# A change to a kernel

A Trainium2 kernel in raw Bass. Each change is traced through the code before it is run; then its result is given, and at the end why.

## The inputs

From the reference program:

~~~python
D_MODEL = 1024
BATCH = 1
SEQ = 256
DEPTH = 2
GRID_W = 64
CTX_LEN = 256
N_EVEN = (DEPTH + 1) // 2
N_ODD = DEPTH // 2
HEAD_DIM = 64
ATTN_HEADS = 8
KV_HEADS = 2
GQA_GROUP = ATTN_HEADS // KV_HEADS
WINDOW = 128
ATTN_BLOCK = 128
ROPE_BASE = 10000.0
GMLP_GROUPS = 8
GMLP_DIM = 64
CHUNK = 128
Q_W = ATTN_HEADS * HEAD_DIM
KV_W = KV_HEADS * HEAD_DIM
A_W = GMLP_GROUPS * GMLP_DIM
IN_W = Q_W + 2 * KV_W + 2 * A_W
MIX_W = Q_W + A_W
POOL_WINDOWS = (2, 4, 8, 16)
POOL_GROUPS = 4
POOL_DIM = D_MODEL // POOL_GROUPS
PEER_HEADS = 8
PEER_NKEYS = 128
PEER_EXPERTS = PEER_NKEYS * PEER_NKEYS
PEER_TOPK = 16
PEER_DKEY = 256
PEER_DHALF = PEER_DKEY // 2
PEER_BLOCK = 128
N_MOD = 6
EPS = 1e-6
N_HEADS = D_MODEL // HEAD_DIM
SB_HEADS = N_HEADS // 4
DIL_HEADS = N_HEADS - SB_HEADS
DIL_PATTERNS = ((128, 1), (512, 4), (2048, 16))
DIL_GROUP_HEADS = DIL_HEADS // len(DIL_PATTERNS)
OUT_WIDTH = (SB_HEADS + DIL_GROUP_HEADS) * HEAD_DIM
BLOCK = 128
N_BUCKETS = 32
D_FF = 2816
def setup_inputs(seed=0):
    out = dict(first_inputs(seed))
    for name, value in second_inputs(seed + 1).items():
        if name != "x":
            out[name + "_2"] = value
    return out
def setup_inputs(seed=0):
    import zlib
    import numpy as np
    out = dict(_drawn_inputs(seed))
    spreads = {}
    factors = {'norm1_g': 3.052,
     'attn_sink': 64.0,
     'gmlp_b_s': 4.895,
     'pool_scale': 5.198,
     'attn_q_norm_2': 8.0,
     'attn_k_norm_2': 8.0,
     'rw_w1_2': 8.0,
     'rw_w2_2': 8.0,
     'rw_a0_2': 2.88,
     'rw_a1_2': 3.211,
     'rw_a2_2': 3.201,
     'rw_kk_2': 28.752,
     'rw_lnx_b_2': 23.297,
     'rw_lnx_g_2': 2.943}
    for name, (base, spread) in spreads.items():
        noise = np.random.default_rng([zlib.crc32(name.encode()), seed]).standard_normal(out[name].shape)
        drawn = base * np.exp(spread * noise) if base else spread * noise
        out[name] = __import__('jax').numpy.asarray(drawn.astype(out[name].dtype))
    for name, factor in factors.items():
        out[name] = (out[name] * factor).astype(out[name].dtype)
    return out
~~~

## The kernel

This version passes the check below. Parts that the changes do not touch are left out, as marked.

~~~python
import numpy as np
import concourse.bass as bass
from concourse import mybir
F32 = mybir.dt.float32
U32 = mybir.dt.uint32
F32R = mybir.dt.float32r
ALU = mybir.AluOpType
ACT = mybir.ActivationFunctionType
AX = mybir.AxisListType.X
P = 128
SEQ = 256
NT = SEQ // P
# ... lines 13 to 17 left out
HD = 64
# ... lines 19 to 29 left out
BLK = 256
# ... lines 31 to 34 left out
RH = 16
C = 32
CH = P // C
# ... lines 38 to 82 left out
    half = N_BUCKETS // 2
# ... lines 84 to 98 left out
        self.sem, self.n = nc.alloc_semaphore(name), 0
    def up(self, ins, by=1):
        ins.then_inc(self.sem, by)
        self.n += by
        return self.n
class Kit:
    def __init__(self, nc, dram):
        self.nc, self.dram, self.counts, self.taken = nc, dram, {}, 0
        self.bank = [nc.alloc_psum_tensor(f"bank{i}", [P, 512], F32) for i in range(8)]
        self.step = {e: Count(nc, f"{e}_step") for e in ("dve", "act", "pool")}
# ... lines 109 to 115 left out
    def dve(self, ins):
        self.nc.vector.wait_ge(self.step["dve"].sem, self.step["dve"].up(ins))
    def act(self, ins):
        self.nc.scalar.wait_ge(self.step["act"].sem, self.step["act"].up(ins))
    def roots(self, act, jobs):
        ready, made = self.count("variance_ready"), self.count("root_made")
        for i, (dst, src) in enumerate(jobs):
# ... lines 123 to 128 left out
    def load(self, eng, dst, src, slow=False):
# ... lines 130 to 133 left out
        self.ring = nc.alloc_sbuf_tensor("weight_ring", [P, SLOTS, 2048], F32)
        self.landed = [nc.alloc_semaphore(f"block_landed{i}") for i in range(SLOTS)]
        self.multiplied = nc.alloc_semaphore("block_multiplied")
# ... lines 137 to 208 left out
def transpose_tokens_split(kit, src, hi, lo, kc=KD):
    jobs = []
    for T in range(NT):
# ... lines 212 to 215 left out
def transpose_tokens(kit, src, dstT, kc=KD):
    jobs = []
    for T in range(NT):
# ... lines 219 to 222 left out
def norm(kit, x, gain, shift, out, load=(), scale=None, ahead=None):
# ... lines 224 to 255 left out
def norm_split(kit, x, gain, scale, shift, out, hi, lo, g_row=None):
# ... lines 257 to 262 left out
    bank = lambda j: kit.bank[j][:, :].rearrange("p (n t) -> p n t", n=4)
# ... lines 264 to 306 left out
def linear_split(kit, src, nblocks, transposed, evacuate, on_dve=False, slots=2, extra=None, extra_evacuate=None,
# ... lines 308 to 313 left out
    with kit.sb("x_high", [P, KD, SEQ], F32R) as x_hi, kit.sb("x_low", [P, KD, SEQ], F32R) as x_lo, \
# ... lines 315 to 320 left out
        with nc.Block() as block:
# ... lines 322 to 339 left out
            def _(pe):
                for b in range(nblocks):
# ... lines 342 to 355 left out
                    for half in range(2):
                        o = kit.bank[b % 4][:, half * BLK:(half + 1) * BLK]
                        cols = slice(half * P, (half + 1) * P)
# ... lines 359 to 402 left out
def add_gated(kit, x, tmp, gate):
    nc = kit.nc
    def evacuate(b, bank):
        cols = slice(b * BLK, (b + 1) * BLK)
# ... lines 407 to 410 left out
def copy_out(kit, dst):
    def evacuate(b, bank):
        return kit.nc.scalar.copy(dst[:, :, b * BLK:(b + 1) * BLK], bank)
    return evacuate
class ModRows:
    def __init__(self, kit, dram):
        self.kit, self.dram = kit, dram
# ... lines 418 to 422 left out
        self.at = {"multiply": 0, "add": 0, "fetch": 0, "store": 0}
# ... lines 424 to 427 left out
    def stored_at(self, vector):
        assert self.vectors.index(vector) < self.at["store"]
        return 16 * self.at["store"]
# ... lines 431 to 437 left out
    def multiply(self, pe, n):
        for b in range(self.at["multiply"], self.at["multiply"] + n):
# ... lines 440 to 445 left out
        self.at["multiply"] += n
    def add(self, dve, n):
        for b in range(self.at["add"], self.at["add"] + n):
# ... lines 449 to 454 left out
        self.at["add"] += n
# ... lines 456 to 461 left out
    def store(self, sp, v):
        l, which = self.vectors[v]
# ... lines 464 to 466 left out
        self.at["store"] += 1
    def fetch(self, sp, n):
        for b in range(self.at["fetch"], self.at["fetch"] + n):
# ... lines 470 to 474 left out
        self.at["fetch"] += n
    def finish(self, sp):
        for v in range(self.at["store"], len(self.vectors)):
            self.store(sp, v)
def opening(kit, dram, rows, bias, xc, hcT, x_hi, x_lo):
# ... lines 480 to 490 left out
    with kit.sb("ss", [P, 3, 2 * NT]) as ss, kit.sb("junk", [P, D]) as junk, \
            kit.sb("first_rows", [P, 2, BLK]) as part, kit.sb("columns", [P, 5 * KD]) as cols, kit.sb("c_silu", [P, 2, KD]) as cs, \
# ... lines 493 to 498 left out
        def _(sp):
            cols_in.up(sp.dma_start(cols[:], dram["columns"]), 16)
# ... lines 501 to 508 left out
            for dst, _, src in bias:
                rows.biased.up(sp.dma_start(dst, src), 16)
            W.issue(sp, nb + SLOTS)
        @block.tensor
        def _(pe):
# ... lines 514 to 518 left out
            def column(v):
                pe.wait_ge(copied.sem, v + 1)
                pe.wait_ge(consts_in.sem, 16)
                for i in range(2):
                    mm = nc.tensor.matmul(kit.bank[6][:, 16 * v + 8 * i:16 * v + 8 * i + 8], part[:, v, i * P:(i + 1) * P],
# ... lines 524 to 547 left out
        def _(act):
            act.wait_ge(cols_in.sem, 16)
            siluced.up(nc.scalar.activation(cs[:].rearrange("p v k -> p (v k)"), cols[:, 0:2 * KD], ACT.Silu))
# ... lines 551 to 555 left out
            for j in range(4, 8):
                i, k = jobs[j]
                act.wait_ge(turned.sem, t0 + j + 1)
                out_c.up(nc.scalar.copy(hcT[:, k:k + 4, (i - NT) * P:(i - NT + 1) * P],
                                        kit.bank[j % 4][:, :].rearrange("p (n t) -> p n t", n=4)))
            for k in range(KD):
                act.wait_ge(shaped.sem, k + 1)
                high.up(nc.scalar.copy(x_hi[:, k, :], hT[:, k, :]))
# ... lines 564 to 567 left out
        def _(dve):
# ... lines 569 to 578 left out
            def part_copy(v):
                dve.wait_ge(multiplied, MOD_CHUNKS * (v + 1))
                copied.up(nc.vector.tensor_copy(part[:, v, :], kit.bank[4 + v][:, 0:BLK]))
# ... lines 582 to 599 left out
            for i in range(2):
                src = kit.bank[6][:, 0:32].rearrange("p (a i j v) -> p a i j v", a=2, i=2, j=4)[:, :, i]
                bias_col = cols[:, 2 * KD:4 * KD].rearrange("p (a j i) -> p a j i", a=2, i=2)[:, :, :, i]
# ... lines 603 to 605 left out
            kit.dve(nc.vector.scalar_tensor_tensor(out=gains[:], in0=sc[:, 1], scalar=1.0,
                                                   in1=cols[:, 4 * KD:5 * KD].unsqueeze(2).to_broadcast([P, KD, 2]),
# ... lines 608 to 618 left out
def attend(kit, units, PT, cat_bank, probs_of, values_of):
# ... lines 620 to 649 left out
    def act_side(act):
        for j, (u, a, cs, last) in enumerate(jobs):
# ... lines 652 to 654 left out
            copied.up(nc.scalar.copy(PT[:, j % 4, 0:len(cs), :], kit.bank[j % 4][:, 0:len(cs) * P].rearrange(
                "p (n t) -> p n t", n=len(cs))))
    return pe_side, act_side, m0 + len(jobs)
def window_attention(kit, dram, proj, kvc, cat, gmlp_parts, load, rows_):
# ... lines 659 to 663 left out
    with kit.sb("qT", [P, GQA, SEQ]) as qT, kit.sb("kT", [P, 2 * SEQ]) as kT, kit.sb("sink", [P, HEADS]) as sink:
        with kit.sb("rot", [P, NT, nqk * HD]) as rot, kit.sb("rot2", [P, NT, nqk * HD]) as rot2, \
                kit.sb("turned", [P, NT, nqk * HD]) as turned:
            with nc.Block() as block:
                @block.sync
                def _(sp):
                    kit.load(sp, sink[:], bcast(dram["attn_sink"], HEADS))
                    for dst, src in load:
                        kit.load(sp, dst, src, slow=True)
# ... lines 673 to 818 left out
def mixer(kit, dram, rows, bias):
    with kit.sb("proj", [P, NT, Q_W + 2 * KV_W + 2 * A_W]) as proj, kit.sb("kvc", [P, NT, 2 * KV_W]) as kvc:
        with kit.sb("hcT", [P, KD, SEQ]) as hcT:
            linear_split(kit, lambda hi, lo: opening(kit, dram, rows, bias, proj[:, :, 0:D], hcT, hi, lo), 7, False, copy_out(kit, proj),
                         extra=(Q_W // BLK, hcT), extra_evacuate=lambda bank: kit.nc.scalar.copy(kvc[:], bank),
# ... lines 824 to 827 left out
        linear_split(kit, kit.h, 4, False, add_gated(kit, kit.x, tmp, g1), on_dve=True, rows=rows,
                     rows_per_block=OUT_ROWS, rows_end=True,
                     gate=(g1[:], (0, 2), rows.row(0, 2)), load=[(vec[:, 0], None, bcast(dram["norm2_g"][0:1, :], D)),
                           (vec[:, 1], (0, 4), rows.row(0, 4)), (vec[:, 2], (0, 3), rows.row(0, 3)),
                           (vec[:, 3], (0, 5), rows.row(0, 5))])
def pooling(kit, dram, rows, vec):
# ... lines 834 to 840 left out
    with kit.sb("bands", [P, G, NT, SEQ]) as bands, kit.sb("pooledT", [P, KD, SEQ]) as pT, \
# ... lines 842 to 852 left out
        with nc.Block() as block:
# ... lines 854 to 891 left out
            def _(act):
                for g in range(DIL_GROUPS):
                    act.wait_ge(rowed.sem, 2 + g)
                    row_copied.up(nc.scalar.copy(bias_rows[:, g, :], kit.bank[4 + g][0:J, :]))
                for g in range(G):
                    act.wait_ge(pooled.sem, p0 + 2 * g + 2)
                    copied.up(nc.scalar.copy(pT[:, 2 * g:2 * g + 2, :], kit.bank[g][:, :].rearrange("p (a n) -> p a n", a=2)))
# ... lines 899 to 913 left out
def peer(kit, dram, layer, rows, vec):
# ... lines 915 to 934 left out
    with kit.sb("rows", [P, ROW_SLOTS, 2 * D]) as ring, kit.sb("x_high", [P, KD, SEQ], F32R) as x_hi, \
# ... lines 936 to 947 left out
        itop, pos, part = halves(places[:, 0]), tiles_of(places[:, 1, 0:32]), pairs(places[:, 2])
# ... lines 949 to 1040 left out
        def _(act):
            def make_high(hh):
# ... lines 1043 to 1045 left out
                high_made.up(nc.scalar.copy(w_high[:], W.ring[:, (b0 + hh) % SLOTS, :]))
            def take_query(hh):
# ... lines 1048 to 1050 left out
                emptied.up(nc.scalar.copy(qT, kit.bank[hh % 2][:, :].rearrange("p (s t) -> p s t", s=2)))
            def take_scores(hh):
# ... lines 1053 to 1055 left out
                copied.up(nc.scalar.copy(sc[:], kit.bank[2][:, :].rearrange("p (t s n) -> p t s n", t=NT, s=2)))
# ... lines 1057 to 1065 left out
            for j, (T, k) in enumerate(jobs):
                act.wait_ge(turned.sem, t0 + j + 1)
                high.up(nc.scalar.copy(place(x_hi, T, k), spread(j)))
# ... lines 1069 to 1104 left out
        def _(dve):
            step = kit.step["dve"]
# ... lines 1107 to 1111 left out
            def route(g):
# ... lines 1113 to 1115 left out
                for T in tiles:
                    dve.wait_ge(copied.sem, c0 + hh + 1)
                    top16s(kit, dve, [(top[:, T, s], itop[:, T, s], sc[:, T, s], spare[:, T, s], 0) for s in range(2)])
                    dve.wait_ge(step.sem, step.n)
# ... lines 1120 to 1122 left out
                for T in tiles:
                    made = step.up(nc.vector.tensor_tensor(
# ... lines 1125 to 1127 left out
                    dve.wait_ge(step.sem, step.n)
                    if T == tiles[-1]:
                        shifted.up(nc.vector.tensor_tensor(gate[:, a:b, hh * TOPK:(hh + 1) * TOPK], best[:, a:b],
                                                           best[:, a:b, 0:1].to_broadcast([P, n, TOPK]), ALU.subtract))
                        nc.vector.tensor_scalar(part[:, 0, a:b], pos[:, a:b], 4, None, ALU.logical_shift_right)
                        kit.dve(nc.vector.tensor_scalar(part[:, 1, a:b], pos[:, a:b], 15, None, ALU.bitwise_and))
                    yield
                kit.dve(nc.vector.tensor_copy(fpart[:, :, a:b], part[:, :, a:b]))
# ... lines 1136 to 1162 left out
            def finish(T):
                dve.wait_ge(summed.sem, su0 + total - TOPK * (NT - 1 - T))
                for half, bank in enumerate(sums(T)):
                    cols = slice(half * 512, (half + 1) * 512)
                    made = nc.vector.tensor_tensor(out[:, cols], bank[:, :], g2[:, cols], ALU.mult)
# ... lines 1168 to 1218 left out
def top16s(kit, dve, jobs):
    nc = kit.nc
    step = kit.step["dve"]
    last = [n for _, _, _, _, n in jobs]
    for stage in range(5):
        for j, (values, indices, data, spare, _) in enumerate(jobs):
            if last[j]:
                dve.wait_ge(step.sem, last[j])
# ... lines 1227 to 1236 left out
            last[j] = step.up(ins)
# ... lines 1238 to 1245 left out
def swiglu(kit, dram, layer, which):
# ... lines 1247 to 1259 left out
    with kit.sb("hT_high", [P, KD, SEQ], F32R) as hT, kit.sb("hT_low", [P, KD, SEQ], F32R) as hT_low, \
# ... lines 1261 to 1268 left out
        with nc.Block() as block:
# ... lines 1270 to 1324 left out
            def _(act):
                def make_high(b, reg=None):
# ... lines 1327 to 1330 left out
                    nc.scalar.copy(hi, w).then_inc(high_made.sem, 1)
# ... lines 1332 to 1396 left out
        transpose_tokens(kit, cat, hT, kc=4)
# ... lines 1398 to 1422 left out
def turn_and_attend(kit, proj, tT, cat, QK0, V0, bias):
    cols = [i * P for i in range(4)] + [QK0 + i * P for i in range(12)]
    jobs = []
    for T in range(NT):
        for c in range(0, 16, 4):
            jobs.append(([proj[:, T, cols[c + i]:cols[c + i] + P] for i in range(4)],
# ... lines 1429 to 1463 left out
def stick_breaking(kit, proj, tT, cat):
# ... lines 1465 to 1467 left out
        kit.count(n) for n in ("sb_scored", "sb_z", "sb_log", "sb_kept", "sb_after", "sb_logw", "sb_exped", "sb_ready",
                               "sb_mixed"))
    base = {c: c.n for c in (scored, zed, logged, kept, summed, logw, weighed, ready, mixed)}
    with kit.sb("z", [P, H, NT, SEQ]) as z, kit.sb("lg", [P, H, NT, SEQ]) as lg, kit.sb("lk", [P, H, NT, SEQ]) as lk, \
# ... lines 1472 to 1497 left out
        def _(act):
# ... lines 1499 to 1511 left out
            nc.scalar.copy(cat[:, :, 0:H * HD], kit.bank[0][:, :].rearrange("p (t n) -> p t n", t=NT))
# ... lines 1513 to 1589 left out
def load_only(kit, pairs):
    loaded = kit.count("loaded")
    l0 = loaded.n
    with kit.nc.Block() as block:
        @block.sync
        def _(sp):
            for dst, src in pairs:
                kit.load(sp, dst, src)
            sp.wait_ge(loaded.sem, l0 + 16 * len(pairs))
def vector_only(kit, body, roots=(), load=()):
    loaded = kit.count("loaded")
    l0 = loaded.n
    with kit.nc.Block() as block:
        @block.sync
        def _(sp):
            for dst, src in load:
                kit.load(sp, dst, src)
# ... lines 1607 to 1614 left out
def time_mix(kit, dram):
# ... lines 1616 to 1619 left out
    with sb("R", [P, NT, D]) as R, sb("K", [P, NT, D]) as K, sb("V", [P, NT, D]) as V, sb("A", [P, NT, D]) as A, \
            sb("KK", [P, NT, D]) as KK, sb("G", [P, NT, D]) as G, sb("bonus", [P, NT, RH]) as bonus, \
            sb("chunk_decay", [P, KD, NT, CH]) as PC:
        with sb("L", [P, NT, D]) as L, sb("mixT", [P, 6 * KD]) as mixT:
            mix = projections(kit, dram, R, K, V, A, L, mixT)
            with sb("ln", [P, 2, D]) as ln, sb("key_rows", [P, 3, D]) as rows, sb("chunk_table", [P, P + 2 * C]) as chunks:
                low_rank(kit, dram, mix, A, L, G, rows, chunks)
                wkv(kit, dram, R, K, V, A, KK, L, rows, chunks, ln, bonus, PC)
                finish_mix(kit, R, V, G, bonus, ln)
        mix_out(kit, R)
def project_mixes(kit, shift, mix, scratch, out):
# ... lines 1631 to 1637 left out
    with kit.sb("mix_high", [P, 2, KD, SEQ], F32R) as x_hi, kit.sb("mix_low", [P, 2, KD, SEQ], F32R) as x_lo, \
# ... lines 1639 to 1659 left out
        def _(act):
            for b in range(nb + slots):
                if b in split_before:
# ... lines 1663 to 1666 left out
                    mix_high.up(nc.scalar.copy(x_hi[:, m % 2], tmp[m % 2]))
                if b < nb:
# ... lines 1669 to 1671 left out
                    high_made.up(nc.scalar.copy(high[:, b % slots, :], W.ring[:, (b0 + b) % SLOTS, :]))
                if b >= slots:
                    e = b - slots
                    act.wait_ge(W.multiplied, b0 + e + 1)
                    emptied.up(nc.scalar.copy(out[e // per][:, :, e % per * BLK:(e % per + 1) * BLK],
# ... lines 1677 to 1690 left out
def projections(kit, dram, R, K, V, A, L, mixT):
# ... lines 1692 to 1699 left out
    def mix(i, dst):
        for k in range(KD):
            ins = nc.vector.scalar_tensor_tensor(out=dst[:, k], in0=xx[:, k], scalar=mixT[:, i * KD + k:i * KD + k + 1],
                                                 in1=hT[:, k], op0=ALU.mult, op1=ALU.add)
        return ins
    project_mixes(kit, shift, mix, (L, A), (R, K, V))
    return mix
def low_rank(kit, dram, mix, A, L, G, rows, chunks):
# ... lines 1708 to 1710 left out
    with kit.sb("mixed", [P, 3, KD, SEQ]) as xm:
        with kit.sb("w1", [P, KD, 64]) as w1, kit.sb("a1", [P, KD, 64]) as a1, kit.sb("g1", [P, KD, 160]) as g1, \
# ... lines 1713 to 1726 left out
            with nc.Block() as block:
# ... lines 1728 to 1746 left out
                def _(act):
# ... lines 1748 to 1751 left out
                    for n, dst in enumerate((L, A)):
                        act.wait_ge(biased.sem, z0 + 4 * n + 4)
                        nc.scalar.activation(dst[:], dst[:], ACT.Sigmoid)
                    for q in range(4):
                        act.wait_ge(outer.sem, o0 + 8 + q + 1)
                        nc.scalar.copy(G[:, q // 2, q % 2 * 512:(q % 2 + 1) * 512], kit.bank[4 + q][:, :])
                @block.vector
                def _(dve):
                    for n, (dst, row) in enumerate(((L, w0), (A, a0))):
                        for q in range(4):
                            T, cols = q // 2, slice(q % 2 * 512, (q % 2 + 1) * 512)
                            dve.wait_ge(outer.sem, o0 + 4 * n + q + 1)
                            biased.up(nc.vector.tensor_tensor(dst[:, T, cols], kit.bank[(4 if n == 0 else 0) + q][:, :],
                                                              row[:, cols], ALU.add))
# ... lines 1766 to 1769 left out
def wkv(kit, dram, R, K, V, A, KK, L, rows, chunks, ln, bonus, PC):
    nc, W = kit.nc, kit.weights
    CT, NS, HALF = NT * CH, NT * RH, 8 * HD
    rate = float(np.exp(-0.5))
    chunk = lambda c: slice(c * C, (c + 1) * C)
    other = lambda c: chunk(c + 1 - c % 2 * 2)
    pair = lambda c: slice(c // 2 * 2 * C, c // 2 * 2 * C + 2 * C)
    side = lambda hh: slice(hh % 2 * HD, (hh % 2 + 1) * HD)
    cols = lambda hh: slice(hh * HD, (hh + 1) * HD)
    at_u = lambda c: slice(c % 2 * C, c % 2 * C + C)
    at_y = lambda c: slice((1 - c % 2) * C, (1 - c % 2) * C + C)
    by_tile = lambda a: a.rearrange("p (t n) -> p t n", t=NT)
    slot = lambda i: W.ring[:, i, :]
    up, down, before, rest = (by_tile(slot(i)) for i in range(4))
    Kd, Ad, Q, WU = L, up, up, rest
    KV = W.ring[:, 1:3, :].rearrange("p s (c n) -> p (s c) n", c=4)
    XT, terms = (slot(4)[:, i * C * C:(i + 1) * C * C].rearrange("p (j t) -> p j t", j=C) for i in range(2))
    sy = slot(5)[:, 0:C * C].rearrange("p (j t) -> p j t", j=C)
    inv = slot(5)[:, C * C:2 * C * C].rearrange("p (u t) -> p u t", t=C)
    KT0, BT0 = (kit.hT[:].rearrange("p a n -> p (a n)")[:, i * D:(i + 1) * D].rearrange("p (a n) -> p a n", n=P) for i in range(2))
    GV = kit.h
# ... lines 1791 to 1797 left out
    parted = kit.count("state_decayed")
    k_state, a_state, bonus_read, weighed = (kit.count(n) for n in ("k_state", "a_state", "bonus_products", "bonus_weighed"))
    within, within_out, kv, kv_out = (kit.count(n) for n in ("within_made", "within_copied", "kv_made", "kv_copied"))
    made, made_act, made_dve = kit.count("w_made"), kit.count("w_copied_act"), kit.count("w_copied_dve")
    read, filled, written, grown, shown = (kit.count(n) for n in ("state_read", "u_filled", "state_products", "state_grown", "state_shown"))
    shared, drained, first_done = kit.count("u_shared"), kit.count("shares_drained"), kit.count("first_tile_done")
    r0, m0 = ready.n, rooted.n
    with kit.sb("arT", [P, NT, 2 * KD, 4, C]) as arT, kit.sb("turned_keys", [P, 2, KD, P]) as turned1, \
            kit.sb("gram_a", [P, NS, 2 * C]) as GA, kit.sb("gram_k", [P, NS, 2 * C]) as GK, kit.sb("state", [P, KD, HD]) as S, \
            kit.sb("state_part", [P, KD, HD]) as part, kit.sb("key_norms", [P, 2, NS]) as rs, nc.Block() as block:
        BT, KT = (BT0, turned1[:, 0]), (KT0, turned1[:, 1])
        Y = by_tile(GK[:].rearrange("p u t -> p (u t)"))
        squares = by_tile(GK[:].rearrange("p u t -> p (u t)"))
# ... lines 1811 to 1814 left out
        flipped = lambda b: kit.bank[b][:, :].rearrange("p (t j) -> p j t", j=C)
        w1_part = lambda T, c: arT[:, T, c // 2::2, c % 2 * 3, :]
        by_pair = lambda c: kit.bank[c][:, 0:KD * C].rearrange("p (k t) -> p k t", t=C)
        spread = lambda bank: kit.bank[bank][:, :].rearrange("p (x f t) -> p x f t", f=2, t=C)
        plain = lambda bank: kit.bank[bank][:, :].rearrange("p (n t) -> p n t", n=4)
        in_group = lambda a, g, i: a.rearrange("p (b i d) -> p b i d", i=2, d=HD)[:, 4 * g:4 * g + 4, i]
        quarter = lambda a, q: a[:, q // 2, q % 2 * 512:(q % 2 + 1) * 512]
        steps = [(n, n // CH, n % CH) for n in range(CT)]
        @block.sync
        def _(sp):
# ... lines 1825 to 1828 left out
            sp.wait_ge(grown.sem, 2 * (CT - 1))
            W.issue(sp, W.used + SLOTS)
        @block.tensor
        def _(pe):
# ... lines 1833 to 1840 left out
            for k in range(KD):
                for T in range(NT):
                    n = (k * NT + T) * CH
                    mm = nc.tensor.matmul(kit.bank[4][:, n:n + CH], L[:, T, k * P:(k + 1) * P], kit.ends, start=True, stop=True)
            summed.up(mm)
            pe.wait_ge(exped.sem, 16)
            def turn(src):
                for t in range(C):
                    for c in range(CH):
                        mm = nc.tensor.matmul(kit.bank[4 + t // 16][chunk(c), t % 16 * C:(t % 16 + 1) * C], src(c, t),
                                              kit.ident[chunk(c), chunk(c)], start=True, stop=True, tile_position=(c * C, c * C))
                    if t % 16 == 15:
                        turned_s.up(mm)
            for j, (name, T) in enumerate(jobs):
# ... lines 1855 to 1864 left out
                if name == "kk":
                    pe.wait_ge(placed.sem, 2 * j + 2)
                    for hh in range(RH):
                        for c in range(CH):
                            mm = nc.tensor.matmul(kit.bank[2 * T + hh % 2][chunk(c), hh // 2 * 2 * C:(hh // 2 + 1) * 2 * C],
                                                  BT[T][side(hh), hh // 2, chunk(c)], block_of(T, hh, c), start=True, stop=True)
                        if hh // 2 == KD - 1:
                            grams_a.up(mm)
                if (name, T) == ("k", 0):
                    pe.wait_ge(masked_a.sem, 2 * NT)
                    turn(lambda c, t: GA[chunk(c), :, c % 2 * C + t])
                if name == "k":
                    pe.wait_ge(placed.sem, 2 * j + 2)
                    pe.wait_ge(masked_a.sem, 2 * T + 2)
                    for hh in range(RH):
                        for c in range(CH):
                            mm = nc.tensor.matmul(kit.bank[2 * T + hh % 2][chunk(c), hh // 2 * 2 * C:(hh // 2 + 1) * 2 * C],
                                                  KT[T][side(hh), hh // 2, chunk(c)], block_of(T, hh, c), start=True, stop=True)
                        if hh // 2 == KD - 1:
                            grams_k.up(mm)
            for T in range(NT):
# ... lines 1886 to 1902 stand in the diff
                        mm = nc.tensor.matmul(kit.bank[b][side(hh), hh // 2 * HD:(hh // 2 + 1) * HD], K[chunk(c), T, cols(hh)],
                                              V[chunk(c), T, cols(hh)], start=True, stop=True, tile_position=(c * C, hh % 2 * HD))
                kv.up(mm)
            def w2(T, b):
                for half in range(2):
                    for hh in range(8 * half, 8 * half + 8):
                        for c in range(CH):
                            mm = nc.tensor.matmul(kit.bank[b + half][chunk(c), hh % 8 * HD:(hh % 8 + 1) * HD],
                                                  inv[chunk(c), T * RH + hh, :], Q[chunk(c), T, cols(hh)], start=True, stop=True,
                                                  tile_position=(c * C, c * C))
                    made.up(mm)
            def w1(T, chunks_of, b):
                for hh in range(RH):
                    for i, c in enumerate(chunks_of):
                        mm = nc.tensor.matmul(kit.bank[b + i][side(hh), hh // 2 * C:(hh // 2 + 1) * C], KK[chunk(c), T, cols(hh)],
                                              inv[chunk(c), T * RH + hh, :], start=True, stop=True,
                                              tile_position=(c * C, hh % 2 * HD))
                made.up(mm)
            def write(T, c):
                for g in range(2):
                    if (T, c) == (0, 0):
                        pe.wait_ge((made_act, made_dve)[g].sem, 1)
                    else:
                        pe.wait_ge(filled.sem, 4 * (T * CH + c - 1) + 2 * g + 2)
                    for hh in range(8 * g, 8 * g + 8):
                        mm = nc.tensor.matmul(kit.bank[4 + g][side(hh), hh % 8 // 2 * HD:(hh % 8 // 2 + 1) * HD], A[chunk(c), T, cols(hh)],
                                              WU[chunk(c), T, cols(hh)], start=True, stop=True, tile_position=(c * C, hh % 2 * HD))
                    written.up(mm)
            def share(T, half, chunks_of):
                for hh in range(8 * half, 8 * half + 8):
                    for c in chunks_of:
                        mm = nc.tensor.matmul(kit.bank[6 + half][chunk(c), hh % 8 * HD:(hh % 8 + 1) * HD],
                                              GA[chunk(c), T * RH + hh, at_y(c)], WU[chunk(c), T, cols(hh)],
                                              start=True, stop=True, tile_position=(c * C, c * C))
                shared.up(mm)
            pe.wait_ge(kv_out.sem, CT)
            pe.wait_ge(solved.sem, 1)
            turn(lambda c, t: XT[chunk(c), :, t])
# ... lines 1941 to 1943 left out
            w1(0, range(CH), 0)
            pe.wait_ge(a_state.sem, NT)
            write(0, 0)
            for n, T, c in steps[1:]:
# ... lines 1948 to 1950 left out
                if n == CH:
                    pe.wait_ge(made_act.sem, 5)
                    pe.wait_ge(made_dve.sem, 5)
                if n == CH + 2:
                    pe.wait_ge(made_act.sem, 6)
                    pe.wait_ge(made_dve.sem, 6)
                for g in range(2):
# ... lines 1958 to 1960 left out
                    for hh in range(8 * g, 8 * g + 8):
                        mm = nc.tensor.matmul(kit.bank[2 * g + hh % 2][pair(c), hh % 8 // 2 * HD:(hh % 8 // 2 + 1) * HD],
                                              block_of(T, hh, c), S[side(hh), hh // 2, :], start=True, stop=True)
                    read.up(mm)
# ... lines 1965 to 1970 left out
                if n == CH:
                    pe.wait_ge(made_act.sem, 6)
                    pe.wait_ge(made_dve.sem, 6)
                if n in (CH, CH + 1):
                    share(0, n - CH, range(CH))
                if n < CT - 1:
                    write(T, c)
            pe.wait_ge(drained.sem, 2)
            for half in range(2):
                share(1, half, range(CH - 1))
            pe.wait_ge(filled.sem, 4 * (CT - 1))
            c = CH - 1
            for hh in range(RH):
                mm = nc.tensor.matmul(kit.bank[4][chunk(hh % 4), hh // 4 * HD:(hh // 4 + 1) * HD], GA[chunk(c), RH + hh, at_y(c)],
                                      WU[chunk(c), 1, cols(hh)], start=True, stop=True, tile_position=(c * C, hh % 4 * C))
            shared.up(mm)
        @block.scalar
        def _(act):
            def exps(dst, bank, sign, first):
                for q in range(4):
                    act.wait_ge(summed.sem, first + q)
                    exped.up(nc.scalar.activation(quarter(dst, q), kit.bank[bank + q][:, :], ACT.Exp, scale=sign * rate))
            exps(up, 0, -1.0, 1)
            for T in range(NT):
                act.wait_ge(raw.sem, T + 1)
                squared.up(nc.scalar.activation(squares[:, T], KK[:, T], ACT.Square))
            exps(down, 0, 1.0, 1)
            exps(before, 4, -1.0, 5)
            act.wait_ge(ready.sem, m0 + 1)
            rooted.up(nc.scalar.activation(rs[:, 1], rs[:, 1], ACT.Sqrt))
            exps(rest, 0, -1.0, 9)
            act.wait_ge(summed.sem, 13)
            exped.up(nc.scalar.activation(PC[:].rearrange("p k t c -> p (k t c)"), kit.bank[4][:, 0:KD * CT], ACT.Exp, scale=-rate))
            for j, (name, T) in enumerate(jobs):
                for half in range(2):
                    t, k = 2 * j + half, 4 * half
                    act.wait_ge(turned.sem, t + 1)
                    if name in ("r", "kk"):
                        dst, src = (r_part if name == "r" else a_part)(T, k), spread(6 + t % 2)
                    else:
                        dst, src = (KT if name == "k" else BT)[T][:, k:k + 4], plain(6 + t % 2)
                    placed.up(nc.scalar.copy(dst, src))
                if (name, T) == ("k", 0):
# ... lines 2014 to 2025 stand in the diff
            act.wait_ge(turned_s.sem, 3)
            in_act.up(nc.scalar.copy(inv[:, :, 0:16], flipped(4)))
            act.wait_ge(a_state.sem, NT)
            def evacuate(n, dst, src):
                act.wait_ge(made.sem, n)
                made_act.up(nc.scalar.copy(dst, src))
            evacuate(1, WU[:, 0, 0:HALF], kit.bank[6][:, :])
            for c in (0, 2):
                evacuate(3, w1_part(0, c), by_pair(c))
            act.wait_ge(cleared.sem, 3)
            for n, T, c in steps[1:]:
                for g in range(2):
                    act.wait_ge(grown.sem, 2 * n - 1 + g)
                    for k in range(4 * g, 4 * g + 4):
                        ins = nc.scalar.activation(part[:, k], S[:, k], ACT.Copy, scale=PC[:, k, T, c:c + 1])
                    parted.up(ins)
                if n == 1:
                    evacuate(4, WU[:, 1, 0:HALF], kit.bank[6][:, :])
                if n in (2, 3):
                    evacuate(4 + n, w1_part(1, 2 * n - 4), by_pair(6))
                for g in range(2):
                    act.wait_ge(read.sem, 2 * (n - 1) + g + 1)
                    for i in range(2):
                        shown.up(nc.scalar.copy(in_group(Y[chunk(c), T], g, i),
                                                kit.bank[2 * g + i][other(c), 0:4 * HD].rearrange("p (b d) -> p b d", d=HD)))
                if n in (CH, CH + 1):
                    i = n - CH
                    act.wait_ge(shared.sem, i + 1)
                    drained.up(nc.scalar.copy(KV[:, i], kit.bank[6 + i][:, :]))
        @block.vector
        def _(dve):
            step, add, mul = kit.dve, ALU.add, ALU.mult
            tt, stt = nc.vector.tensor_tensor, nc.vector.scalar_tensor_tensor
            for T in range(NT):
                raw.up(tt(KK[:, T], K[:, T], rows[:, 0], mul))
            for T in range(NT):
                step(stt(out=kit.h[:, T], in0=A[:, T], scalar=-1.0, in1=rows[:, 1], op0=add, op1=mul))
                step(stt(out=K[:, T], in0=kit.h[:, T], scalar=1.0, in1=K[:, T], op0=add, op1=mul))
            for T in range(NT):
                dve.wait_ge(squared.sem, T + 1)
                ins = nc.vector.tensor_reduce(rs[:, 0, T * RH:(T + 1) * RH], heads(squares[:, T]), AX, add)
            step(ins)
            ready.up(nc.vector.tensor_scalar(rs[:, 1], rs[:, 0], 1e-24, None, ALU.max))
            for T in range(NT):
                dve.wait_ge(exped.sem, 2 * T + 2)
                r_scaled.up(tt(R[:, T], R[:, T], up[:, T], mul))
            dve.wait_ge(rooted.sem, m0 + 1)
            step(nc.vector.reciprocal(rs[:, 1], rs[:, 1]))
            for T in range(NT):
                step(tt(heads(KK[:, T]), heads(KK[:, T]), wide(rs[:, 1, T * RH:(T + 1) * RH]), mul))
                step(tt(A[:, T], A[:, T], KK[:, T], mul))
                dve.wait_ge(exped.sem, 6 + 2 * T)
                a_scaled.up(tt(Ad[:, T], A[:, T], down[:, T], mul))
# ... lines 2079 to 2081 left out
                k_scaled.up(tt(Kd[:, T], K[:, T], down[:, T], mul))
            def mask(G, grams, masked, T):
                for i in range(2):
                    dve.wait_ge(grams.sem, 2 * T + i + 1)
                    masked.up(tt(G[:, T * RH + i:(T + 1) * RH:2, :], kit.bank[2 * T + i][:, :].rearrange("p (a t) -> p a t", t=2 * C),
                                 chunks[:, P:].unsqueeze(1).to_broadcast([P, KD, 2 * C]), mul))
            for T in range(NT):
                mask(GA, grams_a, masked_a, T)
            for T in range(NT):
                dve.wait_ge(exped.sem, 14 + 2 * T)
                dve.wait_ge(k_scaled.sem, NT)
                k_state.up(tt(K[:, T], K[:, T], rest[:, T], mul))
# ... lines 2094 to 2098 left out
            for i in range(C - 1):
                n, later = C - 1 - i, XT[:, 0:i + 1, i + 1:]
                step(tt(terms[:, 0:i + 1, 0:n], XT[:, 0:i + 1, i].unsqueeze(2).to_broadcast([P, i + 1, n]),
                        sy[:, i, i + 1:].unsqueeze(1).to_broadcast([P, i + 1, n]), mul))
                ins = tt(later, later, terms[:, 0:i + 1, 0:n], add)
                if n > 1:
                    step(ins)
                else:
                    solved.up(ins)
                if i in (4, 10):
                    mask(GK, grams_k, masked_k, i // 10)
            for T in range(NT):
                a_state.up(tt(A[:, T], A[:, T], rest[:, T], mul))
            dve.wait_ge(turned_s.sem, 4)
            in_dve.up(nc.vector.tensor_copy(inv[:, :, 16:], flipped(5)))
            dve.wait_ge(a_state.sem, NT)
            def evacuate(n, dst, src):
                dve.wait_ge(made.sem, n)
                made_dve.up(nc.vector.tensor_copy(dst, src))
            def grow(n):
                for g in range(2):
                    dve.wait_ge(written.sem, 2 * n + g + 1)
                    grown.up(tt(S[:, 4 * g:4 * g + 4], KVp[:, n, 4 * g:4 * g + 4],
                                kit.bank[4 + g][:, 0:4 * HD].rearrange("p (a v) -> p a v", v=HD), add))
            KVp = KV.rearrange("p n (a v) -> p n a v", v=HD)
            evacuate(2, WU[:, 0, HALF:], kit.bank[7][:, :])
            for c in (1, 3):
                evacuate(3, w1_part(0, c), by_pair(c))
            dve.wait_ge(kv_out.sem, CT)
# ... lines 2128 to 2142 stand in the diff
                    evacuate(4 + n, w1_part(1, 2 * n - 3), by_pair(7))
                if n < CT - 1:
                    grow(n)
                if n in (CH - 1, CH):
                    T = n - CH + 1
                    dve.wait_ge(weighed.sem, T + 1)
                    nc.vector.tensor_reduce(bonus[:, T], heads(rows[:, T]), AX, add)
                if n == CH + 1:
                    dve.wait_ge(shown.sem, 4 * (CH - 1))
                    dve.wait_ge(bonus_read.sem, 2)
                    step(tt(R[:, 0], Y[:, 0], GV[:, 0], add))
                if n == CH + 2:
                    dve.wait_ge(drained.sem, 2)
                    first_done.up(tt(R[:, 0], R[:, 0], KV[:, 0:2].rearrange("p c n -> p (c n)"), add))
            dve.wait_ge(shown.sem, 4 * (CT - 1))
            step(tt(R[:, 1], Y[:, 1], GV[:, 1], add))
            for i in range(2):
                h = slice(i * HALF, (i + 1) * HALF)
                dve.wait_ge(shared.sem, 3 + i)
                most = slice(0, (CH - 1) * C)
                tt(R[most, 1, h], R[most, 1, h], kit.bank[6 + i][most, :], add)
            dve.wait_ge(shared.sem, 5)
            for i in range(4):
                last = R[chunk(CH - 1), 1].rearrange("p (a i d) -> p a i d", i=4, d=HD)[:, :, i]
                tt(last, last, kit.bank[4][chunk(i), 0:4 * HD].rearrange("p (a d) -> p a d", d=HD), add)
        @block.gpsimd
        def _(pool):
# ... lines 2170 to 2176 stand in the diff
            for T in range(NT):
                bonus_read.up(nc.gpsimd.tensor_tensor(rows[:, T], R[:, T], Kd[:, T], ALU.mult))
                pool.wait_ge(bonus_read.sem, T + 1)
                weighed.up(nc.gpsimd.tensor_tensor(rows[:, T], rows[:, T], rows[:, 2], ALU.mult))
def finish_mix(kit, R, V, G, bonus, ln):
    nc = kit.nc
    with kit.sb("sq", [P, D]) as sq, kit.sb("st", [P, 4, RH]) as st:
        def body(dve):
            for T in range(NT):
                y, v = R[:, T], V[:, T]
                kit.dve(nc.vector.tensor_reduce(st[:, 0], heads(y), AX, ALU.add))
                kit.dve(nc.vector.tensor_scalar(st[:, 0], st[:, 0], 1.0 / HD, None, ALU.mult))
                kit.dve(nc.vector.tensor_tensor(heads(y), heads(y), wide(st[:, 0]), ALU.subtract))
                kit.dve(nc.vector.tensor_tensor(sq[:], y, y, ALU.mult))
                kit.dve(nc.vector.tensor_reduce(st[:, 1], heads(sq[:]), AX, ALU.add))
                kit.rsqrt(dve, nc.vector.tensor_scalar(st[:, 2], st[:, 1], 1.0 / HD, GN_EPS, ALU.mult, ALU.add), st[:, 3], st[:, 3])
                kit.dve(nc.vector.tensor_tensor(heads(y), heads(y), wide(st[:, 3]), ALU.mult))
                if T == 0:
                    dve.wait_ge(kit.count("ln_landed").sem, 32)
# ... lines 2196 to 2200 left out
        vector_only(kit, body, roots=[(st[:, 3], st[:, 2])] * NT)
def mix_out(kit, R):
    nc = kit.nc
    def add(b, bank):
        c = slice(b * BLK, (b + 1) * BLK)
        return nc.vector.tensor_tensor(kit.x[:, :, c], kit.x[:, :, c], bank, ALU.add)
    linear_split(kit, R, 4, False, add, on_dve=True)
# ... lines 2208 to 2224 left out
def build(nc, dram, out):
    kit = Kit(nc, dram)
    kit.x = nc.alloc_sbuf_tensor("x_res", [P, NT, D], F32)
    kit.h = nc.alloc_sbuf_tensor("h", [P, NT, D], F32)
    kit.hT = nc.alloc_sbuf_tensor("hT", [P, KD, SEQ], F32)
    kit.ones = nc.alloc_sbuf_tensor("ones", [P, P], F32)
    kit.zeros = nc.alloc_sbuf_tensor("zeros", [1, 512], F32)
    kit.eps = nc.alloc_sbuf_tensor("eps", [P, 1], F32)[:]
    kit.spare = nc.alloc_sbuf_tensor("spare8", [P, 8], F32)
    kit.consts = nc.alloc_sbuf_tensor("const_table", [P, sum(n for _, n in CONST_PARTS)], F32)
    at = {}
    o = 0
    for name, n in CONST_PARTS:
        at[name] = kit.consts[:, o:o + n]
        o += n
    kit.pick = at["pick"]
    kit.ident, kit.after, kit.lt, kit.le, kit.ends, kit.iota16 = (at[n] for n in ("ident", "after", "lt", "le", "ends", "iota16"))
    kit.strict = at["strict"].rearrange("p (t n) -> p t n", t=NT)
    kit.window = at["window"].rearrange("p (t n) -> p t n", t=NT)
    kit.cos = at["cos"].rearrange("p (t n) -> p t n", t=NT)
    kit.sin = at["sin"].rearrange("p (t n) -> p t n", t=NT)
    kit.weights = Weights(kit)
# ... lines 2247 to 2320 left out
~~~

## The check

Each version is built for the chip and then run in the instruction-level simulator with its race detector on. The run must end, and the outputs must be finite and agree with the reference within bounds. A version can fail by a data race, a semaphore race, a deadlock, NaN or inf, wrong values, a read of memory that it has not written, or a refusal by the build. The simulator fills memory that was never written with NaN and refuses most reads of bytes that still belong to an earlier tile. The race detector takes semaphore waits and drains, with what follows from them, as order. Queue order serves between TensorE's matmuls and transposes, except in the row-tile case below; on another engine it does not order a compute instruction's write after an earlier compute instruction's read, whatever the distance. It also counts as data races, when nothing orders them, two engines on one PSUM bank and 32-partition quadrant, reads included; two matmuls from different row tiles of one tiling mode into one bank and quadrant; and two Pool instructions in which different Q7 cores both read or both write the same 16 partitions, the cores being counted from each operand's start partition. A wait on an engine's compute instruction covers its earlier compute instructions. Most reads of SBUF or PSUM bytes last written under another tensor's name are refused, padding included.

## Change 1, to the kernel above

~~~diff
--- before.py
+++ after.py
@@ -1886,17 +1886,17 @@
                 pe.wait_ge(masked_k.sem, 2 * T + 2)
                 if T == 0:
                     pe.wait_ge(placed.sem, 2 * len(jobs))
-                for half in range(2):
-                    for hh in range(8 * half, 8 * half + 8):
-                        for c in range(CH):
-                            b = (4 if T == 0 else 0) + c % 2 * 2 + half
-                            mm = nc.tensor.matmul(kit.bank[b][pair(c), hh % 8 * HD:(hh % 8 + 1) * HD], GK[chunk(c), T * RH + hh, :],
-                                                  V[chunk(c), T, cols(hh)], start=True, stop=True,
-                                                  tile_position=(c * C, c // 2 * 2 * C))
-                    within.up(mm)
+                for i, at in enumerate((at_u, at_y)):
+                    for half in range(2):
+                        for hh in range(8 * half, 8 * half + 8):
+                            for c in range(CH):
+                                mm = nc.tensor.matmul(kit.bank[(4 if T == 0 else 0) + 2 * i + half][chunk(c), hh % 8 * HD:(hh % 8 + 1) * HD],
+                                                      GK[chunk(c), T * RH + hh, at(c)], V[chunk(c), T, cols(hh)],
+                                                      start=True, stop=True, tile_position=(c * C, c * C))
+                        within.up(mm)
             for T in range(NT):
                 pe.wait_ge(k_state.sem, T + 1)
-                pe.wait_ge(within_out.sem, 16 * (T + 1))
+                pe.wait_ge(within_out.sem, 4 * (T + 1))
                 for hh in range(RH):
                     for c in range(CH):
                         b = 4 + c if T == 0 else c
@@ -2014,12 +2014,11 @@
                     act.wait_ge(turned_s.sem, 1)
                     in_act.up(nc.scalar.copy(sy[:, :, 0:16], flipped(4)))
             for T in range(NT):
-                for half in range(2):
-                    act.wait_ge(within.sem, 2 * T + half + 1)
-                    for c in range(CH):
-                        bank = kit.bank[(4 if T == 0 else 0) + c % 2 * 2 + half]
-                        within_out.up(nc.scalar.copy(Q[chunk(c), T, half * HALF:(half + 1) * HALF], bank[chunk(c), :]))
-                        within_out.up(nc.scalar.copy(GV[chunk(c), T, half * HALF:(half + 1) * HALF], bank[other(c), :]))
+                for i, dst in enumerate((Q, GV)):
+                    for half in range(2):
+                        act.wait_ge(within.sem, 4 * T + 2 * i + half + 1)
+                        within_out.up(nc.scalar.copy(dst[:, T, half * HALF:(half + 1) * HALF],
+                                                     kit.bank[(4 if T == 0 else 0) + 2 * i + half][:, :]))
             for n, T, c in steps:
                 act.wait_ge(kv.sem, T + 1)
                 kv_out.up(nc.scalar.copy(KV[:, n], kit.bank[4 + n if T == 0 else n - CH][:, :]))
@@ -2128,15 +2127,15 @@
             grow(0)
             for n, T, c in steps[1:]:
                 for g in range(2):
+                    dve.wait_ge(read.sem, 2 * (n - 1) + g + 1)
+                    for i in range(2):
+                        rows_of = in_group(WU[chunk(c), T], g, i)
+                        filled.up(tt(rows_of, kit.bank[2 * g + i][chunk(c), 0:4 * HD].rearrange("p (b d) -> p b d", d=HD), rows_of, add))
+                for g in range(2):
                     dve.wait_ge(parted.sem, 2 * (n - 1) + g + 1)
                     a = slice(4 * g, 4 * g + 4)
                     ins = tt(KVp[:, n, a], KVp[:, n, a], part[:, a], add)
                 step(ins)
-                for g in range(2):
-                    dve.wait_ge(read.sem, 2 * (n - 1) + g + 1)
-                    for i in range(2):
-                        rows_of = in_group(WU[chunk(c), T], g, i)
-                        filled.up(tt(rows_of, kit.bank[2 * g + i][chunk(c), 0:4 * HD].rearrange("p (b d) -> p b d", d=HD), rows_of, add))
                 if n == 1:
                     evacuate(5, WU[:, 1, HALF:], kit.bank[7][:, :])
                 if n in (2, 3):
@@ -2170,7 +2169,7 @@
             cleared.up(nc.gpsimd.memset(XT, 0.0))
             pool.wait_ge(cleared.sem, 1)
             cleared.up(nc.gpsimd.memset(slot(4)[:, 0:C * C:C + 1], 1.0))
-            pool.wait_ge(within_out.sem, 16 * NT)
+            pool.wait_ge(within_out.sem, 4 * NT)
             cleared.up(nc.gpsimd.memset(Y[chunk(0), 0, :], 0.0))
             pool.wait_ge(a_state.sem, NT)
             pool.wait_ge(k_scaled.sem, NT)
~~~

### Trace

1. The hunks, in order.
   - PE `within`: one M=64 matmul per (half, head, chunk) into `pair(c)` becomes two M=32 matmuls (`at_u`, `at_y`) into `chunk(c)`. Banks are `4|0 + 2*i + half`, and there are four `within` increments per T.
   - PE kv wait: `within_out` threshold 16*(T+1) becomes 4*(T+1).
   - ScalarE evacuation: four whole-bank copies per T into `Q` and `GV`, waiting on `within` 4T+2i+half+1.
   - VectorE: the `filled` adds into `WU` move ahead of the `parted` wait, the `KVp[:, n]` adds and `step(ins)`.
   - Pool: wait 16*NT becomes 4*NT.

2. Does the split product give the same values? Before, `GK[chunk(c), .., 0:64]` produced rows of `pair(c)`. For c=0, columns `at_u`=0:32 landed on partitions 0:32 (to `Q`) and `at_y`=32:64 landed on 32:64, which `other(0)` read into `GV`. For c=3, `at_u`=32:64 landed on 96:128 and `at_y`=0:32 on 64:96. Now both land on `chunk(c)`. `Q` takes i=0 and `GV` takes i=1, with the same contraction over `V[chunk(c)]`. Widths are 8 heads x 64 = 512 columns, one bank. Values are unchanged.

3. Are there row-tile conflicts? In one bank, row tile c writes only quadrant c at `tile_position=(c*C, c*C)`. For T=0, i=0, half=0 that is bank 4, quadrants 0 to 3, each from its own row tile. `first_mm` clears bits only in the written quadrant's bank, and no group accumulates, so (Trainium skill, "PSUM — Partial Sum Buffer") no partial sum is lost. The operands are 32x32 and 32x64, legal shapes.

4. Are the banks free? T=0 uses 4 to 7 after `placed` 2*len(jobs) and `masked_k` 2. The VectorE mask that gives those values runs inside the solve, after the `sy` products begin. T=1 uses 0 to 3 after `masked_k` 4, when all gram banks are read. The bank sets equal the earlier ones.

5. Counts. `within`: T=0 gives 1 to 4, T=1 gives 5 to 8; ScalarE waits 4T+2i+half+1 = 1..4, 5..8. The first wait (1) covers bank 4, the middle one (T=0, i=1, half=1: 4) bank 7, the last (8) bank 3. `within_out`: four per T, 4 then 8. PE kv for T=0 needs 4 (banks 4 to 7 read) and for T=1 needs 8 (banks 0 to 3 read). Pool needs 8 before clearing `Y[chunk(0), 0]`, which lies in `GK`; 8 implies every `within` matmul reading `GK` ended. All printed thresholds agree.

6. Is each copied byte written? Each bank's four quadrants and 512 columns are covered by 8 heads x 4 chunks, so `bank[:, :]` reads nothing stale. Closed.

7. VectorE reorder, n=1: `filled` reads `WU[chunk(1), 0]`, written by `evacuate(1)` on ScalarE and `evacuate(2)` on VectorE. Did the removed earlier `step` wait matter? PE waited `made_act` 1 and `made_dve` 1 in `write(0, 0)` before the n=1 `read` matmuls, and VectorE waits `read` 1 and 2. Ordered. At n=4, `WU[chunk(0), 1]` comes from the fourth `made_act` and fourth `made_dve`; PE waits both at 5 when n == CH, before `read`. Ordered.

8. Deadlock? `read` for n does not need the `KVp` add for n; `parted` needs `grown` 2n-1+g: 1,2 at n=1 and 13,14 at n=7, all from `grow(n-1)`. `written` for n needs `filled` 4(n-1)+2g+2, now given sooner. No cycle appears.

9. `part` reuse: at n=2 ScalarE rewrites `part` after `grown` 3 and 4, issued after `step(ins)` of n=1, which completes both adds. Middle trips close the same way.

10. What follows the `KVp` add on the last trip? At n=7 there is no `grow(7)`, but the loop still runs `tt(KVp[:, 7, a], KVp[:, 7, a], part[:, a], add)`. `KV` is `W.ring[:, 1:3]` split in four per slot, so `KV[:, 7]` is the last 512 columns of ring slot 2. Who reuses slot 2?

11. In this same Block, sync runs `sp.wait_ge(grown.sem, 2 * (CT - 1))` and then `W.issue(sp, W.used + SLOTS)`, which by its argument refills the whole ring by DMA. `grown` 14 belongs to `grow(6)`. The n=7 add follows `parted` 13 and 14, and ScalarE gives 14 only after `grown` 14. So the `grown` wait never covered that add.

12. What covered it before? The sync waits in lines 1825 to 1828 are left out. `WU` (slot 3) is read until the last `shared`, number 5, so a full refill needs a wait at least that late. PE reaches `shared` 5 after `pe.wait_ge(filled.sem, 4 * (CT - 1))` = 28. Before the change, `filled` 25 to 28 were issued after `step(ins)` of n=7, so 28 implied the `KVp[:, 7]` adds were complete.

13. Now `filled` 28 is issued before the `parted` waits and those adds. Which increment follows the n=7 add? `first_done` fires at n=6; `evacuate` ends at n=3; `shown` comes from ScalarE and needs only `read`; after the loop only `kit.dve` steps and uncounted `tt` remain. The VectorE self-wait on its step counter orders VectorE alone. No printed signal used by other engines comes later, so the chain to sync no longer holds the add. A DMA write to slot 2 is unordered with the VectorE read and write of `KVp[:, 7]`.

14. The first two subjects close by counts and quadrants. The riskiest place is the last `KVp` add against the ring refill: values would not suffer, since nobody reads `KV[:, 7]` afterwards, but a race detector should report it. The remaining doubt is the left-out body of `issue` and the left-out sync waits. The forecast is a data race on ring slot 2.

Verdict before the run: it fails with a data race (chance of passing: 24 in 100).

### Result

The version failed with a data race.

~~~text
RaceCondition: Single-core race (core 0)
WRITE(weight_ring) without proper synchronization with prior op WRITE(weight_ring) which is DVE instruction #2662, but this WRITE is only synchronized with DVE instructions through #2661. The current op is SDMA packets on HWDGE queue of SP (qSPDynamicHW) engines 0,1,2,3,4,5,6,7,8,9,10,11,12,13,14,15 (#269 on engine 0).
Prior Instruction I-20416 : DVE TensorTensor wait:S[state_decayed]>=13 out=[dt.float32@weight_ring_set+5632:[[12288, 128], [1, 256]]] in=[dt.float32@weight_ring_set+5632:[[12288, 128], [1, 256]], dt.float32@state_part_163_set:[[512, 128], [1, 256]]] op=AluOpType.add 
Current Instruction I-18148 :  SP DMACopy wait:S[block_multiplied]>=159 out=[dt.float32@weight_ring_set+4096:[[12288, 128], [1, 2048]]] in=[dt.float32@in_rw_wo_2_set+786432:[[2048, 128], [1, 2048]]] queue=qSPDynamicHW mode=Copy oob_is_err=True cce_op=AluOpType.bypass single_packet=False ant_dge_precooked=True  update:S[block_landed2]+=16
~~~

## Trying a fix

Steps 10 to 13 found this. `state_decayed` >= 13 is n=7, g=0; offset 5632 opens `KV[:, 7]` in ring slot 2, which the `block_landed2` DMA refills from 4096. #2661 is likely the last `filled` add. `grow(7)` never runs, so skipping the unused final add removes the unordered write.

~~~diff
--- before.py
+++ after.py
@@ -2132,9 +2132,10 @@
                         rows_of = in_group(WU[chunk(c), T], g, i)
                         filled.up(tt(rows_of, kit.bank[2 * g + i][chunk(c), 0:4 * HD].rearrange("p (b d) -> p b d", d=HD), rows_of, add))
-                for g in range(2):
-                    dve.wait_ge(parted.sem, 2 * (n - 1) + g + 1)
-                    a = slice(4 * g, 4 * g + 4)
-                    ins = tt(KVp[:, n, a], KVp[:, n, a], part[:, a], add)
-                step(ins)
+                if n < CT - 1:
+                    for g in range(2):
+                        dve.wait_ge(parted.sem, 2 * (n - 1) + g + 1)
+                        a = slice(4 * g, 4 * g + 4)
+                        ins = tt(KVp[:, n, a], KVp[:, n, a], part[:, a], add)
+                    step(ins)
                 if n == 1:
                     evacuate(5, WU[:, 1, HALF:], kit.bank[7][:, :])
~~~

The last VectorE access to `KV` becomes `grow(6)`, covered by the sync wait for `grown` 14, and `first_done` precedes `filled` 25. No printed reader needs `KV[:, 7]`. `parted` 13 and 14 lose their waits, but the `shown` wait for 28 covers those ScalarE products. The `filled` adds stay early. The left-out sync waits and a race in the following blocks, hidden so far, are the remaining risk. Chance of passing: 87 in 100.

The patched version passed the check.

The run confirms that skipping the n=7 add clears the race; it was not on a chip. That cures it: an unused access goes, no order is added, and no part of the change is given up. The forecast's "The last VectorE access to `KV` becomes `grow(6)`" is false: `first_done` reads `KV[:, 0:2]` later in trip 6. Its cover rests on left-out sync waits. ScalarE's n=7 `part` products, now unused, could be skipped too.

## Why change 1 failed

The deciding rule is the check's: a DMA write must be ordered, by waits or drains and what follows from them, after an earlier read or write of the same bytes by an engine. Before the change, `step(ins)` stood ahead of the `filled` adds of each trip, so the last `filled` count implied completed `KVp` adds. After it, `filled` 28 precedes both n=7 adds and implies neither. A chip is exposed too: by the code nothing holds the DMA for the add, so a late add could overwrite landed weights. Whether it does was not run.

The trace in hindsight. Steps 10 to 13 decided it.

Step 14 is false in "values would not suffer, since nobody reads `KV[:, 7]` afterwards". Those 512 columns also receive the `rw_wo_2` block, and a late add would write into it.

Step 4 is false in that the VectorE mask "gives those values": it gives `masked_k`, while `placed` comes from `nc.scalar.copy`.

Step 13 is false in that `shown` "needs only `read`": at n=7 those copies also queue behind ScalarE's waits for `grown` 13 and 14. The conclusion stands.

Steps 11 and 12 rested on the left-out body of `issue` and left-out sync waits. The message settles that the DMA reaches slot 2 without covering the add; which sync wait carries the order stays likely `shared`. The patched version passed with those left-out lines unchanged.

To carry over. When an instruction whose count other engines wait on is moved ahead of another on the same engine, find every wait that had covered the latter through that count, including the last loop trip and a DMA that refills a borrowed buffer.
